# A change to a kernel

A Trainium2 kernel in raw Bass. Each change is traced through the code before it is run; then its result is given, and at the end why.

## The inputs

From the reference program:

~~~python
D_MODEL = 1024
BATCH = 1
SEQ = 512
DEPTH = 1
D_BRANCH = 512
N_BRANCHES = 3
EPS = 1e-6
GMLP_CHUNK = 128
GMLP_GROUPS = 4
GMLP_GDIM = D_BRANCH // GMLP_GROUPS
GLA_HEADS = 4
GLA_DK = D_BRANCH // 2 // GLA_HEADS
GLA_DV = D_BRANCH // GLA_HEADS
GLA_GATE_RANK = 16
GLA_GATE_TAU = 16.0
GLA_CHUNK = 64
DSA_HEADS = 4
DSA_HDIM = D_BRANCH // DSA_HEADS
DSA_IDX_HEADS = 4
DSA_IDX_DIM = 64
DSA_QBLOCK = 128
DSA_TOPK_MAX = 256
N_BUCKETS = 32
MAX_DISTANCE = 128
N_GROUPS = 4
EXPERTS_PER_GROUP = 4
N_EXPERTS = N_GROUPS * EXPERTS_PER_GROUP
D_EXPERT = 256
TOPK_IN_GROUP = 2
IN_SIZES = (
    D_BRANCH, D_BRANCH,
    GLA_HEADS * GLA_DK, GLA_HEADS * GLA_DK,
    GLA_HEADS * GLA_DV, GLA_HEADS * GLA_DV,
    GLA_GATE_RANK,
    DSA_HEADS * DSA_HDIM, DSA_HEADS * DSA_HDIM, DSA_HEADS * DSA_HDIM,
    DSA_IDX_HEADS * DSA_IDX_DIM, DSA_IDX_DIM, DSA_IDX_HEADS,
    N_BRANCHES * D_MODEL,
)
N_IN = sum(IN_SIZES)
MIX_WIDTH = D_MODEL
HEAD_DIM = 64
NSA_HEADS = 8
CONV_K = 3
def setup_inputs(seed=0):
    out = dict(first_inputs(seed))
    for name, value in second_inputs(seed + 1).items():
        if name != "x":
            out[name + "_2"] = value
    return out
def setup_inputs(seed=0):
    import zlib
    import numpy as np
    out = dict(_drawn_inputs(seed))
    spreads = {}
    factors = {'gmlp_ln_g': 5.03,
     'gmlp_ln_b': 32.152,
     'gmlp_b_s': 3.288,
     'gla_b_gate': 6.562,
     'gla_norm_g': 3.509,
     'dsa_qnorm_g': 8.0,
     'dsa_knorm_g': 8.0,
     'rel_bias': 2.714,
     'b_branch_gate': 4.902,
     'b_group': 49.258,
     'b_router': 55.357}
    for name, (base, spread) in spreads.items():
        noise = np.random.default_rng([zlib.crc32(name.encode()), seed]).standard_normal(out[name].shape)
        drawn = base * np.exp(spread * noise) if base else spread * noise
        out[name] = __import__('jax').numpy.asarray(drawn.astype(out[name].dtype))
    for name, factor in factors.items():
        out[name] = (out[name] * factor).astype(out[name].dtype)
    return out
~~~

## The kernel

This version passes the check below. Parts that the changes do not touch are left out, as marked.

~~~python
from contextlib import ExitStack
import numpy as np
import concourse.bass as bass
from concourse import mybir
from concourse.alu_op_type import AluOpType as ALU
ACT = mybir.ActivationFunctionType
F32 = mybir.dt.float32
F32R = mybir.dt.float32r
U32 = mybir.dt.uint32
AX = mybir.AxisListType
P = 128
S = 512
ST = S // P
D = 1024
KD = D // P
NEG = -1e30
NOT_ADMITTED = -3e38
PIECE = 16
RAW_SLOTS = 3
SPLIT_SLOTS = 2
PARTS = 4
PART = PIECE // PARTS
BANKS = 6
# ... lines 24 to 27 left out
NCMP = S // 16 - 1
# ... lines 29 to 43 left out
REV = 384
FWD = 1024
VEC = REV + FWD
STREAM = ([(f"mod{n}", 2) for n in range(4)]
          + [("av", 2), ("au", 2), ("mod4", 2), ("gqk0", 1), ("mod5", 2), ("gqk1", 1), ("mod6", 2), ("misc0", 1),
             ("mod7", 2), ("misc1", 1), ("mod8", 2), ("gv0", 1), ("mod9", 2), ("gv1", 1), ("merge0", 6), ("gr", 2),
# ... lines 50 to 56 stand in the diff
for _name, _n in STREAM:
    for _ in range(_n):
        KIND.append("mod" if _name.startswith("mod") else "split")
SPLITS, NSPLITS = offsets({"h1": 8, "ya": 4, "yb": 4, "yc": 4, "merged": 8, "h2": 8,
                           "moe0": 8, "moe1": 8, "moe2": 8, "moe3": 8, "n0": 8, "conv": 4, "nsa": 4,
                           "mem": 8, "n2": 8, "mo": 2, "n4": 8, "ffn0": 8, "ffn1": 8, "ffn2": 6})
FFN_TILES = [8, 8, 6]
def build(nc, stream, xT, memT, cols_d, rows_d, const_d, wsT, gate2_d, relT, onehot, router_d,
          cw1_d, cw2_d, peT, out):
    ctx = ExitStack()
    with ctx:
        sems = {}
        def sem(name):
            if name not in sems:
                sems[name] = ctx.enter_context(nc.semaphore("s_" + name))
            return sems[name]
        def sb(name, shape, dt=F32):
            return ctx.enter_context(nc.sbuf_tensor("b_" + name, shape, dt))
        raw = sb("raw", [P, RAW_SLOTS, PIECE * P])
        whi = sb("whi", [P, SPLIT_SLOTS, PIECE * P], F32R)
        wlo = sb("wlo", [P, SPLIT_SLOTS, PIECE * P], F32R)
        hhi = sb("hhi", [P, KD, S], F32R)
        hlo = sb("hlo", [P, KD, S], F32R)
        ahi = sb("ahi", [P, KD, S], F32R)
        alo = sb("alo", [P, KD, S], F32R)
        X = sb("x", [P, KD, S])
        Y = sb("y", [P, KD, S])
# ... lines 84 to 90 left out
        small = sb("small", [P, 544])
        ARENA = 11264
        arena = sb("arena", [P, ARENA])
        ps = ctx.enter_context(nc.psum_tensor("ps", [P, BANKS + 2, 512], F32))
        vec_d = nc.dram_tensor("bias_vectors", (12, VEC), F32, kind="Internal").ap()
        near_d = nc.dram_tensor("bias_near", (12, P, REV), F32, kind="Internal").ap()
        comp_d = nc.dram_tensor("bias_compressed", (8, NCMP, FWD), F32, kind="Internal").ap()
        def ar(off, n):
            assert off + n <= ARENA, (off, n)
            return arena[:, off:off + n]
        def tiles(ap, n):
            return ap.rearrange("p (a n) -> p a n", a=n)
        Xf = X[:, :, :].rearrange("p k s -> p (k s)")
        Yf = Y[:, :, :].rearrange("p k s -> p (k s)")
# ... lines 105 to 112 left out
        def col(name, i=0, n=1):
            return cols[:, COL[name] + i:COL[name] + i + n]
# ... lines 115 to 126 left out
        rstd = ar(9728, 512)
        tmp = [ar(10240, 512), ar(10752, 512)]
# ... lines 129 to 152 left out
        dq = tiles(ar(2048, 2048), 4)
        dk = tiles(ar(0, 2048), 4)
        dv = tiles(Xf[:, 0:2048], ST)
# ... lines 156 to 159 left out
        bt1 = tiles(Xf[:, 2048:3072], 4)
# ... lines 161 to 164 left out
            return accs[n % 2] if n < 4 else accs[2 + n % 2]
        gate3 = [ar(8192 + 512 * m, 512) for m in range(4)]
        rout = ar(2560, 512)
# ... lines 168 to 175 stand in the diff
        vsw = tiles(ar(5120, 1024), ST)
        cw1 = tiles(ar(6144, 4096), 2)
        chid = ar(3072, 128)
        cw2 = ar(3200, 128)
        pe_s = ar(3328, 16)
# ... lines 181 to 193 stand in the diff
        mv_ = tiles(ar(2560, 512), 2)
        mq = tiles(ar(3072, 1024), 2)
        om = tiles(ar(4096, 1024), 2)
        p3 = [ar(5120, 512), ar(5632, 512), ar(6144, 512), ar(6656, 512)]
        pt3 = [ar(7168, 512), ar(7680, 512), ar(8192, 512)]
        probs = {"dsa": p1, "nsa": p2, "mem": p3}
# ... lines 200 to 206 stand in the diff
        squares = []
        square_base = {}
        adds = [0]
        here = {"piece": -1, "tile": PIECE}
        def mark(ins, *keys):
            marks[0] += 1
            ins.then_inc(sem("matmuls_done"), 1)
            for k in keys:
                done[k] = marks[0]
        jobs1 = [("dsa", T, h, T + 1, (T + 1) * P) for T in range(ST) for h in range(4)]
        jobs2 = []
        for T in reversed(range(ST)):
            n = min(T, 2) + 1
            of_tile = [job for j in range(4) for g in range(2)
                       for job in (("win", T, (j, g), n, n * P), ("sel", T, (j, g), T + 1, (T + 1) * P))]
            for g, at in ((0, 3), (1, 6)):
# ... lines 223 to 228 stand in the diff
        def heads(ap):
            return tiles(ap[:, 0:P], 4)[:, :, 0:NCMP]
# ... lines 231 to 251 stand in the diff
                if here["tile"] == PIECE:
                    here["tile"] = 0
                    here["piece"] += 1
                if here["tile"] % PART == 0:
                    split_part(here["tile"] // PART)
                n, slot = here["tile"], here["piece"] % SPLIT_SLOTS
                here["tile"] += 1
                return slot, n * P
            def piece_over(ins, *keys):
                mark(ins, *keys)
                piece_end.append(marks[0])
            def three(o, ahi_, alo_, bhi_, blo_, start, stop):
                pe.matmul(o, ahi_, bhi_, start=start, stop=False)
                pe.matmul(o, ahi_, blo_, start=False, stop=False)
                return pe.matmul(o, alo_, bhi_, start=False, stop=stop)
            def linear(key, outs, nk, hi, lo, k0, frees, split_key=None, n=S, ready=0):
                outs = list(outs)
                if split_key and 2 * nk == PIECE:
                    here["piece"] += 1
                    slot = here["piece"] % SPLIT_SLOTS
                    o = [open_bank((key, m), frees(m) if callable(frees) else frees) for m in outs[:2]]
                    for k in range(nk):
                        if k >= ready:
                            pe.wait_ge(sem("lo"), SPLITS[split_key] + k - ready + 1)
# ... lines 276 to 283 left out
                    outs, split_key = outs[2:], None
                for m in outs:
                    o = open_bank((key, m), frees(m) if callable(frees) else frees)
                    for k in range(nk):
                        if split_key and m == outs[0]:
                            pe.wait_ge(sem("lo"), SPLITS[split_key] + k + 1)
                        slot, c = weight_tile()
                        ins = three(o[:, 0:n], whi[:, slot, c:c + P], wlo[:, slot, c:c + P],
                                    hi[:, k0 + k, 0:n], lo[:, k0 + k, 0:n], k == 0, k == nk - 1)
                        keys = [(key, m)] if k == nk - 1 else []
# ... lines 294 to 297 left out
            def rest_unused(key):
                piece_end.append(done[key])
                here["tile"] = PIECE
            def linear_tokens(key, width, hi, lo, frees, split_key=None, nt=ST):
                per = PIECE * P // width
                o = [open_bank((key, t), frees) for t in range(nt)]
                for k0 in range(0, KD, per):
                    here["piece"] += 1
                    slot = here["piece"] % SPLIT_SLOTS
                    for k in range(k0, k0 + per):
                        if (k - k0) * width % (PART * P) == 0:
                            split_part((k - k0) * width // (PART * P))
                        if split_key:
                            pe.wait_ge(sem("lo"), SPLITS[split_key] + k + 1)
                        for t in range(nt):
                            c = (k - k0) * width
                            ts = slice(t * P, t * P + P)
                            ins = three(o[t][:, 0:width], hi[:, k, ts], lo[:, k, ts],
                                        whi[:, slot, c:c + width], wlo[:, slot, c:c + width],
                                        k == 0, k == KD - 1)
                            if t == nt - 1 and k == k0 + per - 1:
# ... lines 319 to 326 stand in the diff
                                    start=k == 0, stop=k == n - 1)
                    mark(ins, *([key] if k == n - 1 else []))
                    squares.append(marks[0])
            def norm_product(key, n):
# ... lines 331 to 334 left out
                o = open_bank(key, "mean_square_read")
                mark(pe.matmul(o[:, :], ones, sq[0], start=True, stop=True), key)
                squares.extend([marks[0]] * n)
            def mod_products(lo_, hi_):
                for n in range(lo_, hi_):
                    pe.wait_ge(sem("mod_used"), 2 * n + 2)
                    o = open_bank(("mod", n), "mod_read")
# ... lines 342 to 384 left out
            def merge(n, hi, lo, k0, split_key, between=()):
                step = dict(between)
                for half in range(2):
# ... lines 388 to 392 left out
                    if half == 0:
                        pe.wait_ge(sem("lo"), SPLITS[split_key] + 4)
# ... lines 395 to 447 left out
            def index_products(T):
                for h in range(4):
                    r = slice(64 * (h % 2), 64 * (h % 2) + 64)
                    o = open_bank(("idx", T, h), "index_read")
                    mark(pe.matmul(o[:, 0:(T + 1) * P], iq[r, h // 2, T * P:(T + 1) * P], ik[r, 0:(T + 1) * P],
                                   start=True, stop=True), ("idx", T, h))
            for a in range(2):
                linear("dq", range(2 * a, 2 * a + 2), KD, hhi, hlo, 0, "dq_read")
                for h in (2 * a, 2 * a + 1):
                    norm_sum(("sum_og", h), 1)
            index_products(1)
            linear("dk", range(2), KD, hhi, hlo, 0, "dk_read")
            index_products(2)
            linear("dk", range(2, 4), KD, hhi, hlo, 0, "dk_read")
            index_products(3)
            linear_tokens("dv", 512, hhi, hlo, "dv_read")
            def qk_norms(h):
                norm_sum(("sum_dq", h), 1)
                norm_sum(("sum_dk", h), 1)
                if h == 0:
# ... lines 468 to 479 stand in the diff
                        pe.wait_ge(sem(name + "_probs"), n + 1)
                        o = open_bank((name + "T", n), name + "_probsT")
                        pb = probs[name][n % len(probs[name])]
                        for j in range(nt):
                            c, wj = (32 * j, NCMP) if kind == "cmp" else (j * P, P)
                            ins = pe.transpose(o[0:wj, j * P:(j + 1) * P], pb[:, c:c + wj], ident)
                        mark(ins, (name + "T", n))
                    if i > TLAG:
# ... lines 488 to 494 stand in the diff
            def dsa_logits(o, job):
                _, T, h, nt, w = job
                return pe.matmul(o[:, 0:w], dq[:, h, T * P:(T + 1) * P], dk[:, h, 0:w], start=True, stop=True)
            def dsa_values(o, job, pt):
                _, T, h, nt, w = job
# ... lines 500 to 503 left out
            linear(("gate", 2), range(3), KD, hhi, hlo, 0, "gate_read")
            pe.wait_ge(sem("rstd_used"), 1 + 4 + 8)
            attention(jobs1, "dsa", dsa_logits, dsa_values, lambda job: ("dsa_out", job[1]), "dsa_out_read")
            linear(("gate", 2), range(3, 4), KD, hhi, hlo, 0, "gate_read")
            pe.wait_ge(sem("lo"), SPLITS["yc"] + 4)
            linear(("up", 2), range(4), 4, ahi, alo, 0, "up_read")
            linear(("gate", 2), range(4, KD), KD, hhi, hlo, 0, "gate_read")
# ... lines 511 to 535 left out
            o = open_bank("combT", "combT_read")
            for T in range(ST):
                ins = pe.transpose(o[0:16, T * P:(T + 1) * P], scol[:, T * 16:(T + 1) * 16], ident)
            mark(ins, "combT")
            pe.wait_ge(sem("combT_read"), 1)
            for g in range(EXPERTS // EPG):
# ... lines 542 to 546 left out
                    expert_weight(e)
                linear(("ed", g), range(KD), KD, ahi, alo, 0, "ed_read", f"moe{g}")
            norm_product("sum_n0", KD)
# ... lines 550 to 555 stand in the diff
                o = open_bank(("pe", i), "pe_read")
                mark(pe.matmul(o[:, 0:1], pe_acc[:, i * P:(i + 1) * P], ones[:, 0:1], start=True, stop=True), ("pe", i))
            pe.wait_ge(sem("pairs_in"), 16 * 8)
            for i, src in enumerate((kc2, vc2)):
                o = open_bank(("hid", i), "chid")
                for m in range(PIECE):
                    ins = pe.matmul(tiles(o[:, 0:64], 2)[:, :, 0:NCMP], cw1[:, i, m * P:(m + 1) * P],
# ... lines 563 to 568 stand in the diff
                ins = pe.matmul(o[64 * g:64 * g + 64, 0:NCMP], cw2[:, 0:64], chid[:, g * 32:g * 32 + NCMP],
                                start=True, stop=True)
            mark(ins, "kcmp")
            o = open_bank("vcmp", "vcmp_read")
            for g in range(2):
# ... lines 574 to 584 stand in the diff
                ins = pe.transpose(o[:, T * P:T * P + 32], glf[0:32, T * P:(T + 1) * P], ident[0:32, 0:32])
            mark(ins, "glT")
            def nsa_logits(o, job):
                kind, T, (j, g), nt, w = job
                r = slice(64 * g, 64 * g + 64)
                if kind == "cmp":
                    for j in range(4):
                        pe.matmul(o[:, 32 * j:32 * j + NCMP], q2[r, j, T * P:(T + 1) * P], kcmp[r, 0:NCMP],
                                  start=True, stop=False)
                        rb = slice(64 * g, 64 * g + NCMP)
                        ins = pe.matmul(o[:, 32 * j:32 * j + NCMP], bct[rb, j, T * P:(T + 1) * P],
# ... lines 596 to 598 left out
                return pe.matmul(o[:, 0:w], q2[r, j, T * P:(T + 1) * P], key[r, j0 * P:j0 * P + w],
                                 start=True, stop=True)
            def nsa_values(o, job, pt):
                kind, T, (j, g), nt, w = job
# ... lines 603 to 612 left out
                                    pt[:, n * P:(n + 1) * P], start=first and n == 0, stop=kind == "sel" and j == 3 and n == nt - 1)
                return ins
            pe.wait_ge(sem("q2_read"), 4)
# ... lines 616 to 622 stand in the diff
            linear("wout2", range(2, KD), KD, ahi, alo, 0, "wout2_read")
            linear("memk", range(2), KD, hhi, hlo, 0, "memk_read", "mem", n=MEM)
            norm_product("sum_w2", KD)
            linear_tokens("memv", 256, hhi, hlo, "memv_read", nt=2)
            norm_sum("sum_n2", KD)
            linear("memq", range(2), KD, hhi, hlo, 0, "memq_read", "n2")
            def mem_logits(o, job):
                _, T, h, nt, w = job
                r = slice(64 * (h % 2), 64 * (h % 2) + 64)
                return pe.matmul(o[:, 0:w], mq[r, h // 2, T * P:(T + 1) * P], mk[r, h // 2, :], start=True, stop=True)
            def mem_values(o, job, pt):
                _, T, h, nt, w = job
# ... lines 635 to 643 left out
            pe.wait_ge(sem("lo"), SPLITS["mo"] + 2)
# ... lines 645 to 654 left out
        def bank(key, w=512):
            return ps[:, bank_of[key], 0:w]
        def finished(eng, key):
            eng.wait_ge(sem("matmuls_done"), done[key])
# ... lines 659 to 667 left out
        def _(act):
# ... lines 669 to 675 left out
            def run(ins, name, wait=False):
                count[name] = count.get(name, 0) + 1
                ins.then_inc(sem(name), 1)
                if wait:
                    act.wait_ge(sem(name), count[name])
            def squares_of(n, src, ready=None, width=S):
                log_exp_table()
                for k in range(n):
                    i = count.get("squares", 0)
                    if i >= 2:
                        act.wait_ge(sem("matmuls_done"), squares[i - 2])
                    if ready:
                        act.wait_ge(sem(ready[0]), ready[1] + k)
                    run(nc.scalar.activation(sq[i % 2][:, 0:width], src(k), ACT.Square), "squares")
# ... lines 690 to 698 left out
            def rstd_of(key, dim, width=S, slot=0):
                n = count.get("rstd", 0)
                log_exp_table()
                finished(act, key)
                last_use = n if slots[-1:] == [slot] else n - 1
                slots.append(slot)
                if last_use > 0:
                    act.wait_ge(sem("rstd_used"), last_use)
                dst = rstds[slot][:, 0:width]
                run(nc.scalar.activation(dst, bank(key, width), ACT.Ln, bias=eps, scale=1.0 / dim),
                    "mean_square_read", True)
                run(nc.scalar.activation(dst, dst, ACT.Exp, scale=-0.5), "rstd")
            def hi_of(key, i, dst, src=None, bias=None, ready=None, free=None):
                n = SPLITS[key] + i
                assert n == count.get("hi", 0), (key, i, count.get("hi"))
                if ready:
                    act.wait_ge(sem(ready[0]), ready[1])
                else:
                    act.wait_ge(sem("unsplit"), UNSPLIT[key] + i + 1)
                if free:
                    finished(act, free)
                src = tmp[n % 2] if src is None else src
                if bias is None:
                    run(nc.scalar.activation(dst, src, ACT.Copy), "hi")
                else:
                    run(nc.scalar.activation(dst, src, ACT.Identity, bias=bias), "hi")
            def evacuate(key, dst, name, func=ACT.Copy, scale=1.0, bias=0.0, w=512, src=None):
                finished(act, key)
                src = bank(key, w) if src is None else src
                if func != ACT.Copy:
                    table[0] = None
                run(nc.scalar.activation(dst, src, func, scale=scale, bias=bias), name)
# ... lines 731 to 755 left out
            act.wait_ge(sem("lo"), SPLITS["h1"] + KD)
# ... lines 757 to 773 left out
            act.dma_start(near_d[:, :, 0:REV - 1], bass.AP(tensor=vec_d.tensor, offset=vec_d.offset,
                                                           ap=[[VEC, 12], [0, P], [1, REV - 1]])).then_inc(sem("near_out"), 16)
# ... lines 776 to 778 left out
            act.wait_ge(sem("lo"), SPLITS["ya"] + 4)
# ... lines 780 to 824 left out
            act.wait_ge(sem("lo"), SPLITS["yb"] + 4)
            act.wait_ge(sem("near_out"), 16)
            for h in range(4):
                src = bass.AP(tensor=near_d.tensor, offset=near_d.offset + h * P * REV + 127, ap=[[REV - 1, P], [1, 256]])
                act.dma_start(bt1[:, h, :], src).then_inc(sem("bias1_in"), 16)
# ... lines 830 to 835 left out
            def qk_squares(h):
                squares_of(1, lambda k: dq[:, h, :])
                squares_of(1, lambda k: dk[:, h, :])
            def qk_rstds(h):
                rstd_of(("sum_dq", h), P, slot=0)
                rstd_of(("sum_dk", h), P, slot=1)
# ... lines 842 to 847 left out
            gates(1, range(2, 4))
            qk_rstds(2)
            qk_squares(3)
# ... lines 851 to 857 stand in the diff
                        n = i - TLAG
                        kind, T, h, nt, w = jobs[n]
                        ring = probsT[name]
                        if n >= len(ring):
                            finished(act, (name + "V", n - len(ring)))
                        rows_ = NCMP if kind == "cmp" else P
                        evacuate((name + "T", n), ring[n % len(ring)][0:rows_, 0:nt * P], name + "_probsT",
                                 src=ps[0:rows_, bank_of[(name + "T", n)], 0:nt * P])
                    if i < len(jobs):
                        kind, T, h, nt, w = jobs[i]
                        st = stat[:, 4 * (i % 4):4 * (i % 4) + 4]
                        pb = probs[name][i % len(probs[name])]
                        if kind != "cmp":
                            act.wait_ge(sem(name + "_max"), sum(job[0] != "cmp" for job in jobs[:i + 1]))
                        if kind == "cmp":
                            act.wait_ge(sem(name + "_logits_read"), i + 1)
                            run(nc.scalar.activation(heads(pb), heads(pb), ACT.Exp), name + "_exp")
                        elif kind == "mem":
                            run(nc.scalar.activation(pb[:, 0:w], bank((name, i), w), ACT.Exp, bias=st[:, 0:1],
                                                     accum_out=st[:, 2:3]), name + "_logits_read")
                        else:
                            run(nc.scalar.activation(pb[:, 0:w], pb[:, 0:w], ACT.Exp, bias=st[:, 0:1],
                                                     accum_out=st[:, 2:3]), name + "_exp")
# ... lines 881 to 886 stand in the diff
                evacuate(("dsa_out", T), tmp[n % 2], "dsa_out_read")
                t4 = tmp[n % 2].rearrange("p (h t) -> p h t", h=4)
                hi_of("yc", T, ahi[:, 0:4, T * P:(T + 1) * P], src=t4, ready=("dsa_out_read", T + 1))
            gates(2, range(3))
            attention(jobs1, "dsa", dsa_out)
            finished(act, ("dsa_out", ST - 1))
            act.wait_ge(sem("dsa_probs"), len(jobs1))
            act.dma_start(X[:, :, :], xT).then_inc(sem("x_in"), 16)
            act.wait_ge(sem("lo"), SPLITS["yc"] + 4)
            gates(2, range(3, KD))
            for k in range(KD):
                hi_of("merged", k, hhi[:, k, :], src=Y[:, k, :], free=(("gate", 2), 7))
# ... lines 899 to 901 left out
            rstd_of("sum_h2", D)
# ... lines 903 to 910 left out
            for g in range(EXPERTS // EPG):
                for e in range(EPG * g, EPG * g + EPG):
# ... lines 913 to 918 left out
                    evacuate(("comb", e), combs[e % 2], "comb_read")
                    for m in range(2):
                        i = 2 * (e % EPG) + m
                        hi_of(f"moe{g}", i, ahi[:, i, :], free=(("ed", g - 1), 7) if g else None)
# ... lines 923 to 925 left out
            rstd_of("sum_n0", D)
            for k in range(KD):
                hi_of("n0", k, hhi[:, k, :])
            act.wait_ge(sem("lo"), SPLITS["n0"] + KD)
            act.dma_start(cw1[:, :, :], cw1_d).then_inc(sem("comp_in"), 16)
            act.dma_start(cw2, cw2_d).then_inc(sem("comp_in"), 16)
            act.dma_start(pe_s, peT).then_inc(sem("comp_in"), 16)
            act.wait_ge(sem("comp_out"), 16)
            for h in range(8):
# ... lines 935 to 940 stand in the diff
            for i, dst in enumerate((kc2, vc2)):
                for g in range(2):
                    r = slice(64 * g, 64 * g + 64)
                    act.dma_start(dst[0:64, g, :], kcvc[r, i, :]).then_inc(sem("pairs_in"), 16)
                    act.dma_start(dst[64:128, g, 0:S - 1], kcvc[r, i, 1:S]).then_inc(sem("pairs_in"), 16)
            for m in range(2):
# ... lines 947 to 952 stand in the diff
            for i in range(2):
                finished(act, ("hid", i))
                src = ps[:, bank_of[("hid", i)], 0:64].rearrange("p (g n) -> p g n", g=2)[:, :, 0:NCMP]
                dst = chid[:, 64 * i:64 * i + 64].rearrange("p (g n) -> p g n", g=2)[:, :, 0:NCMP]
                run(nc.scalar.activation(dst, src, ACT.Gelu_apprx_tanh, bias=pos_hid[:, i:i + 1]), "chid")
# ... lines 958 to 983 stand in the diff
            for k in range(4):
                hi_of("nsa", k, ahi[:, 4 + k, :])
            finished(act, ("nsa_out", ST - 1))
            act.dma_start(memx, memT).then_inc(sem("mem_in"), 16)
            for k in range(2):
                evacuate(("wout2", k), Y[:, k, :], "wout2_read")
            act.wait_ge(sem("mem_in"), 16)
            squares_of(KD, lambda k: memx[:, k, :], width=MEM)
            rstd_of("sum_mem", D, MEM)
            for k in range(KD):
                hi_of("mem", k, hhi[:, k, 0:MEM], src=tmp[(SPLITS["mem"] + k) % 2][:, 0:MEM])
            for k in range(KD):
                if k >= 2:
                    evacuate(("wout2", k), Y[:, k, :], "wout2_read")
# ... lines 998 to 1010 left out
            def mem_out(T):
                evacuate(("mem_out", T), om[:, :, T * P:(T + 1) * P], "mem_out_read",
                         src=bank(("mem_out", T), 256).rearrange("p (a t) -> p a t", a=2))
# ... lines 1014 to 1042 left out
        def _(dve):
            count = {}
            def run(ins, name="step", wait=True):
                count[name] = count.get(name, 0) + 1
                ins.then_inc(sem("dve_" + name if name == "step" else name), 1)
                if wait:
                    dve.wait_ge(sem("dve_" + name if name == "step" else name), count[name])
            V = nc.vector
            def lo_of(key, i, dst, dst_hi, src=None, bias=None):
                n = SPLITS[key] + i
                assert n == count.get("lo", 0)
                dve.wait_ge(sem("hi"), n + 1)
                src = tmp[n % 2] if src is None else src
                hi32 = dst_hi.bitcast(F32)
                if bias is None:
                    run(V.tensor_tensor(dst, src, hi32, ALU.subtract), "lo")
                else:
                    run(V.scalar_tensor_tensor(dst, src, bias, hi32, op0=ALU.add, op1=ALU.subtract), "lo")
            def split(key, n, produce, hi, lo, k0=0, bias=None, w=S):
                for i in range(n + 1):
                    if i < n:
                        produce(i, tmp[(SPLITS[key] + i) % 2][:, 0:w])
                    if i:
                        j = i - 1
                        lo_of(key, j, lo[:, k0 + j, 0:w], hi[:, k0 + j, 0:w], tmp[(SPLITS[key] + j) % 2][:, 0:w],
                              bias(j) if bias else None)
# ... lines 1069 to 1076 left out
            def wait_rstd():
                count["norms"] = count.get("norms", 0) + 1
                dve.wait_ge(sem("rstd"), count["norms"])
            def normed(n, src, g, w=S):
                def produce(i, dst):
                    run(V.scalar_tensor_tensor(dst, src(i), g(i), rstd[:, 0:w], op0=ALU.mult, op1=ALU.mult),
                        "unsplit")
                    if i == n - 1:
                        run(V.memset(small[:, 360:361], 0.0), "rstd_used")
                return produce
# ... lines 1087 to 1163 left out
            for n in range(8):
                c_ = slice(n * P, (n + 1) * P)
                run(V.tensor_tensor_scan(bcum[:, c_], ones, edec[:, c_], 0.0, ALU.mult, ALU.add), wait=n == 7)
# ... lines 1167 to 1291 left out
            def attention(jobs, name, bias_of, gate_of=None, after=None):
# ... lines 1293 to 1347 left out
            def with_bias(bt, scale, o, pb, nt, sem_name):
# ... lines 1349 to 1444 left out
            for g in range(EXPERTS // EPG):
# ... lines 1446 to 1453 left out
                for k in range(KD):
# ... lines 1455 to 1457 left out
                    else:
                        run(V.tensor_tensor(Y[:, k, :], bank((("ed", g), k)), Y[:, k, :], ALU.add), "ed_read")
                    if g == EXPERTS // EPG - 1:
                        run(V.scalar_tensor_tensor(X[:, k, :], Y[:, k, :], mod[:, 40 + k:41 + k], X[:, k, :],
                                                   op0=ALU.mult, op1=ALU.add), "ffn1_added")
                        add_squares_behind("sum_n0", k)
            def norm_gain(n):
                return lambda k: col("norms", 8 * n + k)
            wait_rstd()
            split("n0", KD, normed(KD, lambda k: X[:, k, :], norm_gain(0)), hhi, hlo)
            dve.wait_ge(sem("comp_in"), 16 * 3)
            for m in range(PIECE):
                for i in range(2):
                    a_, w_ = pe_acc[:, i * P:(i + 1) * P], cw1[:, i, m * P:(m + 1) * P]
                    if m == 0:
                        run(V.tensor_scalar(a_, w_, pe_s[:, 0:1], None, ALU.mult))
# ... lines 1474 to 1493 stand in the diff
                kind, T, (j, g), nt, w = job
                with_bias(bt2[:, 4 * g + j, :], 1.0, o, pb, nt, "nsa_logits_read")
                if kind == "win" and nt == 3:
                    run(V.tensor_tensor(pb[:, 0:P], pb[:, 0:P], band, ALU.add))
            def nsa_gate(job):
                kind, T, (j, g), nt, w = job
                if kind == "cmp":
                    return glt[:, T, 12 * g:12 * g + 10:3]
# ... lines 1502 to 1508 stand in the diff
                wait_rstd()
                for k in range(KD):
                    t = tmp[k % 2]
                    run(V.scalar_tensor_tensor(t, Y[:, k, :], col("norms", 8 * n + k), rstd, op0=ALU.mult, op1=ALU.mult),
                        "rstd_used" if k == KD - 1 else "step")
                    run(V.tensor_tensor(X[:, k, :], X[:, k, :], t, ALU.add), name)
            wait_rstd()
            split("mem", KD, normed(KD, lambda k: memx[:, k, :], lambda k: col("mem_norm", k), MEM), hhi, hlo, w=MEM)
# ... lines 1517 to 1520 left out
            split("n2", KD, normed(KD, lambda k: X[:, k, :], norm_gain(2)), hhi, hlo)
            attention(jobs3, "mem", None)
            for k in range(2):
                lo_of("mo", k, alo[:, k, :], ahi[:, k, :], om[:, k, :])
# ... lines 1525 to 1566 left out
        def _(sp):
# ... lines 1568 to 1570 left out
            for i, kind in enumerate(KIND):
# ... lines 1572 to 1574 left out
                if i == 3 * RAW_SLOTS + 2:
                    sp.dma_start(Yf[0:33, 2048:2060], relT).then_inc(sem("tables_in"), 16)
                    sp.dma_start(Yf[0:33, 2060:2060 + VEC], onehot).then_inc(sem("tables_in"), 16)
# ... lines 1578 to 1626 left out
def layout(x):
# ... lines 1628 to 1630 left out
    cut = np.cumsum(sizes)[:-1]
# ... lines 1632 to 1655 left out
    q, kc, vc, ks, vs, kw, vw, gl, cb, cc, cx = np.split(
        z["w_in_2"], np.cumsum((512,) + (128,) * 6 + (24, 512, 512))[:], axis=1)
    q = q.reshape(D, 2, 4, 64).transpose(0, 2, 1, 3).reshape(D, 512)
    parts["kcvc"] = [moving_tiles(kc), moving_tiles(vc)]
    parts["kskw"] = [moving_tiles(ks), moving_tiles(kw)]
    parts["vsvw"] = [moving_rows(np.concatenate([vs, vw], 1))]
    parts["conv"] = [moving_tiles(w[:, j * P:(j + 1) * P]) for j in range(4) for w in (cc, cx, cb)]
    parts["q"] = [moving_tiles(q)]
    parts["gl"] = [moving_tiles(np.concatenate([gl, np.zeros((D, 2 * P - 24), np.float32)], 1))]
    wo2 = z["w_out_2"]
    wo2 = np.concatenate([wo2[512:], wo2[:512].reshape(2, 4, 64, D).transpose(1, 0, 2, 3).reshape(512, D)], 0)
    parts["wout2"] = [moving_tiles(wo2)]
# ... lines 1668 to 1707 left out
def kernel(**inputs):
# ... lines 1709 to 1713 left out
    for name in _ORDER:
        a = np.ascontiguousarray(laid[name])
        arrays[f"in_{name}"] = a
        args.append(nc.dram_tensor(f"in_{name}", a.shape, mybir.dt.from_np(a.dtype), kind="ExternalInput").ap())
    args.append(nc.dram_tensor("out_0", (P, KD, S), F32, kind="ExternalOutput").ap())
# ... lines 1719 to 1722 left out
~~~

## The check

Each version is built for the chip and then run in the instruction-level simulator with its race detector on. The run must end, and the outputs must be finite and agree with the reference within bounds. A version can fail by a data race, a semaphore race, a deadlock, NaN or inf, wrong values, a read of memory that it has not written, or a refusal by the build. The simulator fills memory that was never written with NaN and refuses most reads of bytes that still belong to an earlier tile.

## Change 1, to the kernel above

~~~diff
--- before.py
+++ after.py
@@ -50,7 +50,7 @@
              ("dq", 2), ("dk", 2), ("dv", 2), ("mod10", 2), ("merge1a", 2), ("mod11", 2), ("merge1b", 4),
              ("merge2", 6), ("wout", 4)]
           + [(f"moe{g}", 12) for g in range(4)]
-          + [("kcvc", 1), ("kskw", 1), ("vsvw", 1), ("conv", 6), ("q", 2), ("gl", 1), ("wout2", 4),
+          + [("kcvc", 1), ("kskw", 1), ("vsvw", 1), ("q", 2), ("gl", 1), ("conv", 6), ("wout2", 4),
              ("memk", 1), ("memv", 1), ("memq", 1), ("memo", 1), ("ffn0", 12), ("ffn1", 12), ("ffn2", 9)])
 NPIECES = sum(n for _, n in STREAM)
 KIND = []
@@ -168,8 +168,8 @@
         combT = arena[0:16, 0:512]
         sil = [ar(512, 512), ar(1024, 512)]
         combs = [ar(1536, 512), ar(2048, 512)]
-        kc2 = ar(0, 1024).rearrange("p (g t) -> p g t", g=2)
-        vc2 = ar(1024, 1024).rearrange("p (g t) -> p g t", g=2)
+        kc2 = Yf[:, 0:1024].rearrange("p (g t) -> p g t", g=2)
+        vc2 = Yf[:, 1024:2048].rearrange("p (g t) -> p g t", g=2)
         kcvc = tiles(ar(2048, 1024), 2)
         ks2 = ar(4096, 512)
         kw2 = ar(4608, 512)
@@ -181,13 +181,13 @@
         pe_acc = ar(3344, 256)
         vcmp = small[0:NCMP, 216:344]
         convc = ar(8192, 512)
-        convo = tiles(ar(6144, 2048), 4)
-        glf = ar(8192, 512)
+        convo = tiles(ar(2048, 2048), 4)
+        glf = ar(10240, 512)
         q2 = tiles(ar(0, 2048), 4)
-        bt2 = tiles(ar(2048, 2048), 8)
-        bct = Yf[:, 0:2048].rearrange("p (j t) -> p j t", j=4)
-        p2 = [ar(8192, 512), ar(10240, 512), ar(10752, 512), rstd]
-        pt2 = [ar(8704, 512), ar(9216, 512), Yf[:, 2048:2560]]
+        bt2 = tiles(alo[:, 4:8, :].bitcast(F32).rearrange("p k s -> p (k s)"), 8)
+        bct = ahi[:, 4:8, :].bitcast(F32)
+        p2 = [Yf[:, 512 * n:512 * n + 512] for n in range(4)]
+        pt2 = [Yf[:, 512 * n:512 * n + 512] for n in range(4, 7)]
         onsa = tiles(ar(6144, 2048), 4)
         memx = tiles(ar(0, 2048), 8)
         mk = tiles(ar(2048, 512), 2)
@@ -200,7 +200,9 @@
         probsT = {"dsa": pt1, "nsa": pt2, "mem": pt3}
         done = {}
         marks = [0]
-        opened = []
+        bank_groups = {"main": list(range(BANKS)), "out": [BANKS, BANKS + 1], "side": []}
+        turn = {"main": 0, "out": 0, "side": 0}
+        released_by = {}
         bank_of = {}
         handed = {}
         piece_end = []
@@ -223,6 +225,12 @@
                 of_tile.insert(at, ("cmp", T, (0, g), 4, NCMP))
             jobs2 += of_tile
         jobs3 = [("mem", T, h, 2, MEM) for T in range(ST) for h in range(4)]
+        CONV_STEPS = 12 * KD
+        def conv_steps_by(i):
+            return min(CONV_STEPS, 2 * KD + -(-(i + 1) * (CONV_STEPS - 2 * KD) // 58))
+        conv_over = [min(i for i in range(72) if conv_steps_by(i) >= KD * (m + 1)) for m in range(12)]
+        CONV_SUM = conv_over[-1] + 4
+        CONV_SPLIT = CONV_SUM + 2
         last_job = {name: {job[1]: i for i, job in enumerate(jobs)}
                     for name, jobs in (("dsa", jobs1), ("nsa", jobs2), ("mem", jobs3))}
         TLAG = 3
@@ -231,21 +239,19 @@
         block = ctx.enter_context(nc.Block())
         @block.tensor
         def _(pe):
-            def open_bank(key, frees):
-                n = len(opened)
-                if n >= BANKS:
-                    pe.wait_ge(sem(opened[n - BANKS][0]), opened[n - BANKS][1])
+            def open_bank(key, frees, group="main"):
+                b = bank_groups[group][turn[group] % len(bank_groups[group])]
+                turn[group] += 1
+                if b in released_by:
+                    pe.wait_ge(sem(released_by[b][0]), released_by[b][1])
                 handed[frees] = handed.get(frees, 0) + 1
-                opened.append((frees, handed[frees]))
-                bank_of[key] = n % BANKS
-                return ps[:, n % BANKS, :]
-            def open_output(key, frees):
-                n = handed.get(frees, 0)
-                if n >= 2:
-                    pe.wait_ge(sem(frees), n - 1)
-                handed[frees] = n + 1
-                bank_of[key] = BANKS + n % 2
-                return ps[:, BANKS + n % 2, :]
+                released_by[b] = frees, handed[frees]
+                bank_of[key] = b
+                return ps[:, b, :]
+            def share_banks(**groups):
+                bank_groups.update(groups)
+                for group in groups:
+                    turn[group] = 0
             def split_part(part):
                 pe.wait_ge(sem("weights_split"), PARTS * here["piece"] + part + 1)
             def weight_tile():
@@ -319,8 +325,8 @@
                                 piece_over(ins, *([(key, t)] if k == KD - 1 else []))
                             elif k == KD - 1:
                                 mark(ins, (key, t))
-            def norm_sum(key, n, width=S):
-                o = open_bank(key, "mean_square_read")
+            def norm_sum(key, n, width=S, group="main"):
+                o = open_bank(key, "mean_square_read", group)
                 for k in range(n):
                     pe.wait_ge(sem("squares"), len(squares) + 1)
                     ins = pe.matmul(o[:, 0:width], ones, sq[len(squares) % 2][:, 0:width],
@@ -468,12 +474,14 @@
                     mod_products(10, 12)
             merge(1, ahi, alo, 4, "yb", {(0, 0): lambda: qk_norms(0), (0, 2): lambda: qk_norms(1),
                                          (0, 4): lambda: qk_norms(2), (1, 0): lambda: qk_norms(3)})
-            def attention(jobs, name, logits, values, out_key, out_open):
+            def attention(jobs, name, logits, values, out_key, out_open, beside=None):
                 outs = {}
                 for i in range(len(jobs) + TLAG + 1):
                     if i < len(jobs):
                         o = open_bank((name, i), name + "_logits_read")
                         mark(logits(o, jobs[i]), (name, i))
+                    if beside:
+                        beside(i)
                     if 0 <= i - TLAG < len(jobs):
                         n = i - TLAG
                         kind, T, h, nt, w = jobs[n]
@@ -488,7 +496,7 @@
                         n = i - TLAG - 1
                         key = out_key(jobs[n])
                         if key not in outs:
-                            outs[key] = open_output(key, out_open)
+                            outs[key] = open_bank(key, out_open, "out")
                         pe.wait_ge(sem(name + "_probsT"), n + 1)
                         ins = values(outs[key], jobs[n], probsT[name][n % len(probsT[name])])
                         mark(ins, key, (name + "V", n))
@@ -550,6 +558,9 @@
             linear("kcvc", range(2), KD, hhi, hlo, 0, "kcvc_read", "n0")
             linear("kskw", range(2), KD, hhi, hlo, 0, "kskw_read")
             linear_tokens("vsvw", 256, hhi, hlo, "vsvw_read")
+            linear("q2", range(4), KD, hhi, hlo, 0, "q2_read")
+            linear("gl", range(1), KD, hhi, hlo, 0, "gl_read")
+            rest_unused(("gl", 0))
             pe.wait_ge(sem("comp_in"), 16 * 3)
             pe.wait_ge(sem("pe_sum"), 2)
             for i in range(2):
@@ -563,6 +574,27 @@
                                     src[:, :, 2 * m:2 * m + 16 * (NCMP - 1) + 1:16],
                                     start=m == 0, stop=m == PIECE - 1)
                 mark(ins, ("hid", i))
+            conv_out, conv_at = [None], [0]
+            def conv_steps(upto):
+                while conv_at[0] < upto:
+                    m, k = divmod(conv_at[0], KD)
+                    conv_at[0] += 1
+                    if k == 0:
+                        conv_out[0] = open_bank(("conv", m), "cc_read" if m % 3 == 0 else "conv_read", "side")
+                    slot, c = weight_tile()
+                    ins = three(conv_out[0], whi[:, slot, c:c + P], wlo[:, slot, c:c + P], hhi[:, k, :], hlo[:, k, :],
+                                k == 0, k == KD - 1)
+                    keys = [("conv", m)] if k == KD - 1 else []
+                    if here["tile"] == PIECE:
+                        piece_over(ins, *keys)
+                    elif keys:
+                        mark(ins, *keys)
+            def conv_beside(i):
+                conv_steps(conv_steps_by(i))
+                if i == CONV_SUM:
+                    norm_sum("sum_conv", 4, group="side")
+            share_banks(main=[0, 1, 2, 3, 4], out=[6], side=[5, 7])
+            conv_steps(KD)
             pe.wait_ge(sem("chid"), 2)
             o = open_bank("kcmp", "kcmp_read")
             for g in range(2):
@@ -574,11 +606,7 @@
                 ins = pe.matmul(o[0:NCMP, g * 64:g * 64 + 64], chid[:, 64 + g * 32:64 + g * 32 + NCMP],
                                 cw2[:, 64:128], start=True, stop=True)
             mark(ins, "vcmp")
-            linear("conv", range(12), KD, hhi, hlo, 0, lambda m: "cc_read" if m % 3 == 0 else "conv_read")
-            norm_sum("sum_conv", 4)
-            linear("q2", range(4), KD, hhi, hlo, 0, "q2_read")
-            linear("gl", range(1), KD, hhi, hlo, 0, "gl_read")
-            rest_unused(("gl", 0))
+            conv_steps(2 * KD)
             pe.wait_ge(sem("gl_read"), 1)
             o = open_bank("glT", "glT_read")
             for T in range(ST):
@@ -616,7 +644,9 @@
             pe.wait_ge(sem("bias_cmp_in"), 16 * 8)
             pe.wait_ge(sem("kcmp_read"), 1)
             pe.wait_ge(sem("vcmp_read"), 1)
-            attention(jobs2, "nsa", nsa_logits, nsa_values, lambda job: ("nsa_out", job[1]), "nsa_out_read")
+            attention(jobs2, "nsa", nsa_logits, nsa_values, lambda job: ("nsa_out", job[1]), "nsa_out_read",
+                      conv_beside)
+            share_banks(main=[0, 1, 2, 3, 4, 5], out=[6, 7], side=[])
             norm_sum("sum_nsa", 4)
             linear("wout2", range(2), KD, ahi, alo, 0, "wout2_read", "nsa", ready=4)
             norm_sum("sum_mem", KD, MEM)
@@ -851,7 +881,7 @@
             gates(1, range(4, 6))
             qk_rstds(3)
             gates(1, range(6, 8))
-            def attention(jobs, name, out_of):
+            def attention(jobs, name, out_of, after=None):
                 log_exp_table()
                 for i in range(len(jobs) + TLAG + 2):
                     if 0 <= i - TLAG < len(jobs):
@@ -881,6 +911,8 @@
                     n = i - TLAG - 2
                     if n >= 0 and last_job[name][jobs[n][1]] == n:
                         out_of(jobs[n][1])
+                    if after:
+                        after(i)
             def dsa_out(T):
                 n = SPLITS["yc"] + T
                 act.wait_ge(sem("lo"), n - 1)
@@ -935,6 +967,10 @@
                 src = bass.AP(tensor=comp_d.tensor, offset=comp_d.offset + h * NCMP * FWD + 480,
                               ap=[[FWD - 16, NCMP], [1, S]])
                 act.dma_start(bct[64 * (h // 4):64 * (h // 4) + NCMP, h % 4, :], src).then_inc(sem("bias_cmp_in"), 16)
+            for h in range(8):
+                src = bass.AP(tensor=near_d.tensor, offset=near_d.offset + (4 + h) * P * REV + 127,
+                              ap=[[REV - 1, P], [1, 256]])
+                act.dma_start(bt2[:, h, :], src).then_inc(sem("bias2_in"), 16)
             for m in range(2):
                 evacuate(("kcvc", m), kcvc[:, m, :], "kcvc_read")
             act.wait_ge(sem("kcvc_read"), 2)
@@ -947,6 +983,9 @@
                 evacuate(("kskw", m), [ks2, kw2][m], "kskw_read")
             for T in range(ST):
                 evacuate(("vsvw", T), vsw[:, T, :], "vsvw_read", w=256)
+            for m in range(4):
+                evacuate(("q2", m), q2[:, m, :], "q2_read", scale=0.125)
+            evacuate(("gl", 0), glf, "gl_read", ACT.Sigmoid)
             for i in range(2):
                 evacuate(("pe", i), pos_hid[:, i:i + 1], "pe_read", w=1)
             act.wait_ge(sem("pe_read"), 2)
@@ -958,26 +997,23 @@
             table[0] = None
             evacuate("kcmp", kcmp[:, 0:NCMP], "kcmp_read", w=NCMP)
             evacuate("vcmp", vcmp, "vcmp_read", src=ps[0:NCMP, bank_of["vcmp"], 0:128])
-            for h in range(8):
-                src = bass.AP(tensor=near_d.tensor, offset=near_d.offset + (4 + h) * P * REV + 127,
-                              ap=[[REV - 1, P], [1, 256]])
-                act.dma_start(bt2[:, h, :], src).then_inc(sem("bias2_in"), 16)
-            for j in range(4):
-                if j:
-                    act.wait_ge(sem("conv_read"), 2 * j - 1)
-                evacuate(("conv", 3 * j), convc, "cc_read")
-            squares_of(4, lambda k: convo[:, k, :], ("conv_out", 1))
-            rstd_of("sum_conv", 512)
-            for k in range(4):
-                hi_of("conv", k, ahi[:, k, :])
-            for m in range(4):
-                evacuate(("q2", m), q2[:, m, :], "q2_read", scale=0.125)
-            evacuate(("gl", 0), glf, "gl_read", ACT.Sigmoid)
+            def conv_read(i):
+                for j in range(4):
+                    if i == conv_over[3 * j] + 1:
+                        if j:
+                            act.wait_ge(sem("conv_read"), 2 * j - 1)
+                        evacuate(("conv", 3 * j), convc, "cc_read")
+                if i == CONV_SUM - 1:
+                    squares_of(4, lambda k: convo[:, k, :], ("conv_out", 1))
+                if i == CONV_SUM + 1:
+                    rstd_of("sum_conv", 512)
+                if 0 <= i - CONV_SPLIT < 4:
+                    k = i - CONV_SPLIT
+                    hi_of("conv", k, ahi[:, k, :])
             def nsa_out(T):
                 evacuate(("nsa_out", T), onsa[:, :, T * P:(T + 1) * P], "nsa_out_read",
                          src=bank(("nsa_out", T)).rearrange("p (a t) -> p a t", a=4))
-            act.wait_ge(sem("lo"), SPLITS["conv"] + 4)
-            attention(jobs2, "nsa", nsa_out)
+            attention(jobs2, "nsa", nsa_out, conv_read)
             act.wait_ge(sem("nsa_out_read"), ST)
             squares_of(4, lambda k: onsa[:, k, :])
             rstd_of("sum_nsa", 512)
@@ -1474,20 +1510,29 @@
                     else:
                         run(V.scalar_tensor_tensor(a_, w_, pe_s[:, m:m + 1], a_, op0=ALU.mult, op1=ALU.add),
                             "pe_sum" if m == PIECE - 1 else "step")
-            for j in range(4):
-                finished(dve, ("conv", 3 * j + 1))
-                dve.wait_ge(sem("cc_read"), j + 1)
+            conv_normed = normed(4, lambda k: convo[:, k, :], lambda k: col("gn_conv", k))
+            def conv_product(i):
                 u, y = tmp
-                run(V.tensor_tensor(u, bank(("conv", 3 * j + 1)), convc, ALU.mult), "conv_read")
-                run(V.tensor_scalar(y, u, col("conv_w", j), None, ALU.mult))
-                for t in (1, 2):
-                    run(V.scalar_tensor_tensor(y[:, t:S], u[:, 0:S - t], col("conv_w", 4 * t + j), y[:, t:S],
-                                               op0=ALU.mult, op1=ALU.add))
-                finished(dve, ("conv", 3 * j + 2))
-                run(V.tensor_tensor(convo[:, j, :], bank(("conv", 3 * j + 2)), y, ALU.mult), "conv_read")
-                run(V.memset(small[:, 361:362], 0.0), "conv_out")
-            wait_rstd()
-            split("conv", 4, normed(4, lambda k: convo[:, k, :], lambda k: col("gn_conv", k)), ahi, alo)
+                for j in range(4):
+                    if i == conv_over[3 * j + 1] + 1:
+                        finished(dve, ("conv", 3 * j + 1))
+                        dve.wait_ge(sem("cc_read"), j + 1)
+                        run(V.tensor_tensor(u, bank(("conv", 3 * j + 1)), convc, ALU.mult), "conv_read")
+                        run(V.tensor_scalar(y, u, col("conv_w", j), None, ALU.mult))
+                        for t in (1, 2):
+                            run(V.scalar_tensor_tensor(y[:, t:S], u[:, 0:S - t], col("conv_w", 4 * t + j), y[:, t:S],
+                                                       op0=ALU.mult, op1=ALU.add))
+                    if i == conv_over[3 * j + 2] + 1:
+                        finished(dve, ("conv", 3 * j + 2))
+                        run(V.tensor_tensor(convo[:, j, :], bank(("conv", 3 * j + 2)), y, ALU.mult), "conv_read")
+                        run(V.memset(small[:, 361:362], 0.0), "conv_out")
+                k = i - CONV_SPLIT
+                if k == 0:
+                    wait_rstd()
+                if 0 <= k < 4:
+                    conv_normed(k, tmp[(SPLITS["conv"] + k) % 2])
+                if 0 < k <= 4:
+                    lo_of("conv", k - 1, alo[:, k - 1, :], ahi[:, k - 1, :])
             finished(dve, "glT")
             run(V.tensor_copy(glt, tiles(bank("glT"), ST)[:, :, 0:24]), "glT_read")
             def nsa_bias(job, o, pb):
@@ -1502,7 +1547,7 @@
                 n = (4 * g + j) * 3 + ("cmp", "sel", "win").index(kind)
                 return glt[:, T, n:n + 1]
             dve.wait_ge(sem("bias2_in"), 16 * 8)
-            attention(jobs2, "nsa", nsa_bias, nsa_gate)
+            attention(jobs2, "nsa", nsa_bias, nsa_gate, conv_product)
             wait_rstd()
             split("nsa", 4, normed(4, lambda k: onsa[:, k, :], lambda k: col("gn_nsa", k)), ahi, alo, 4)
             def residual(n, name):
~~~

### Trace

1. The hunks in order:
   - Stream: `q`, `gl` move before `conv`.
   - `kc2`/`vc2` go to Yf 0:2048. `convo` goes to arena 2048:4096, `glf` to 10240:10752, `bt2` to alo[4:8], `bct` to ahi[4:8], and `p2`/`pt2` to Yf 0:3584.
   - `open_bank` gains groups, with a release record per bank. `open_output` is removed.
   - `conv_steps_by`, `conv_over`, `CONV_SUM` and `CONV_SPLIT` are new.
   - `norm_sum` takes a group, and PE attention takes `beside`.
   - `q2`/`gl` products move up. `conv_steps` and `conv_beside` spread conv over attention, with main 0-4, out 6, side 5 and 7.
   - ACT attention takes `after`. The bias DMAs and the `q2`/`gl` evacuations move up. `conv_read(i)` runs inside attention.
   - The DVE conv work becomes `conv_product(i)` inside attention.

2. Stream and pieces. `gl` fills 8 tiles of its piece and `rest_unused` sets `here["tile"] = PIECE`. Conv then takes 96 tiles, which is 6 pieces, and ends with tile 16. `wout2` advances to the next piece from there. The counts agree with `("conv", 6)`.

3. Buffers in Y. Do the probabilities overwrite `kc2` while PE reads it? DVE writes Yf only for job 0, which follows the `hid` marks on PE's queue, and `matmuls_done` counts in that order. The last readers of Y before them were DVE's own, and ACT waits for `SPLITS["n0"] + KD` on `lo` before its DMAs. This closes.

4. `bct` and `bt2`. The last reads of ahi/alo are `ed` products of group 3. DVE reads those banks before it computes n0, and ACT's wait on n0's `lo` covers them. PE waits for `bias_cmp_in` and DVE for `bias2_in` before use. Closed.

5. `glf` is now `tmp[0]`. Does `u` overwrite it too early? DVE executes `finished(dve, "glT")` before attention, so the transposes have read it. ACT writes it after n0's `lo` reads. It lies just past cw1 (6144 to 10240), so no overlap.

6. `convo` covers `kcvc`, `chid`, `cw2` and `pe_acc`. Its first write follows `finished(dve, ("conv", 2))`. That is later in PE order than `hid`, `kcmp` and `vcmp`, and PE had waited for all of `pairs_in`. Nothing is left to read there.

7. The schedule in numbers. `CONV_STEPS` = 96. `conv_steps_by(0)` = 16 + ceil(80/58) = 18, `conv_steps_by(5)` = 16 + 9 = 25, and `conv_steps_by(57)` = 96. Hence `conv_over[0]` = `conv_over[1]` = 0, `conv_over[2]` = 5, `conv_over[11]` = 57, CONV_SUM = 61 and CONV_SPLIT = 63. The job count is 4 × (16 + 2) = 72, so the last split step, 67, fits the loops.

8. Main banks in attention. The opens run L0 L1 L2 L3 T0 L4 T1 L5. With five banks L4 reuses L0's and L5 reuses L2's. T58 waits for logits 59. Each awaited read belongs to an earlier step, so five banks alone do not lock.

9. Side banks at the start. `share_banks(... side=[5, 7])` sets `turn["side"]` to 0.
   - `conv_steps(KD)` opens conv 0 on bank 5 and records `released_by[5]` = ("cc_read", 1). Its own wait is for an earlier main evacuation, which ACT reaches without conv.
   - `conv_steps(2 * KD)` opens conv 1 on bank 7, formerly released by `dsa_out_read`. It records ("conv_read", 1), and `conv_at[0]` = 16.

10. PE step 0 of attention. It issues the logits of job 0, then `beside(0)` calls `conv_steps(18)`. The loop has 16 < 18, so `divmod(16, 8)` = (2, 0), k == 0. It calls `open_bank(("conv", 2), "conv_read", "side")` with turn 2, which gives bank 5. The line `pe.wait_ge(sem(released_by[b][0]), released_by[b][1])` becomes a wait for `cc_read` >= 1. Who gives that, and can it be given before PE moves?

11. The only increment of `cc_read` is `evacuate(("conv", 3 * j), convc, "cc_read")` inside `conv_read(i)`; the block before attention that held it is removed. For j = 0 the guard is `i == conv_over[3 * j] + 1`, so i == 1. ACT calls it through `if after: after(i)` at the end of its loop body.

12. ACT's road to that call. Step 0 handles job 0, whose logits PE has issued, and `conv_read(0)` emits nothing. Step 1 has `i < len(jobs)`. For T = 3, `of_tile` begins win, sel, win with cmp inserted at 3, so job 1 is `sel`. ACT executes `act.wait_ge(sem(name + "_max"), ...)` with value 2 before the exponent and before `after(1)`.

13. Can `nsa_max` reach 2? DVE's body in attention is left out, but job 1's maximum comes from the logits in the bank opened by `open_bank((name, 1), ...)`. PE issues those at its step 1. PE is still at step 0, behind the wait of step 10. MATMULs start and complete in program order, as the Trainium skill states on its TensorE page, so the logits of job 1 cannot pass that wait.

14. The circle: PE waits for `cc_read` 1, ACT reaches that evacuation only after `nsa_max` 2, DVE needs the logits of job 1, and PE issues those after its wait. Could DVE free it? `conv_product(1)` itself waits for `cc_read` 1, and it never increments that semaphore. No engine is outside the circle with the missing increment.

15. Is the value possibly met by an older count? `handed["cc_read"]` is 1 for conv 0, the first user, and the semaphore stands at 0. The wait is real.

16. A middle trip. Conv 3 opens at step 5 on bank 7 and needs `conv_read` 1, given at DVE step 1, four steps behind. At the end, `sum_conv` opens at step 61 on bank 5, waiting for conv 10's read. ACT's squares at step 60 need `conv_out` from DVE step 58. Those trips have slack; the first one has less than none.

17. The moved buffers and the piece order close. The bank wait at step 0 depends on no timing, and it precedes any output. The forecast is a hang at the first step of the nsa attention, on every schedule.

Verdict before the run: it deadlocks (chance of passing: 4 in 100).

### Result

The version deadlocked.

~~~text
DeadlockException: Deadlock detected!
simulate(): machine quiescent with 27 timeline(s) still parked — deadlock:
  core 0 I-10439: parked on SemWait { wait: SyncWait { sync_type: semaphore, id: 207, ant_name: Some("s_nsa_max"), wait_mode: sem_ge_imm, wait_value: Some(2), wait_reg: None }, receive_overhead_ns: 8 }
  core 0 I-13423: parked on SemWait { wait: SyncWait { sync_type: semaphore, id: 102, ant_name: Some("s_matmuls_done"), wait_mode: sem_ge_imm, wait_value: Some(380), wait_reg: None }, receive_overhead_ns: 7 }
[cut]
~~~

## Trying a fix

Steps 10 to 14 found this. I-10439, at `s_nsa_max` 2, is ACT before job 1's exponent; I-13423, at `s_matmuls_done` 380, is likely DVE awaiting job 1's logits. The cut list should hold PE's `cc_read` wait. Conv 0 is finished earlier, so its evacuation belongs before attention.

~~~diff
--- before.py
+++ after.py
@@ -999,8 +999,7 @@
             evacuate("vcmp", vcmp, "vcmp_read", src=ps[0:NCMP, bank_of["vcmp"], 0:128])
             def conv_read(i):
-                for j in range(4):
+                for j in range(1, 4):
                     if i == conv_over[3 * j] + 1:
-                        if j:
-                            act.wait_ge(sem("conv_read"), 2 * j - 1)
+                        act.wait_ge(sem("conv_read"), 2 * j - 1)
                         evacuate(("conv", 3 * j), convc, "cc_read")
                 if i == CONV_SUM - 1:
@@ -1014,4 +1013,5 @@
                 evacuate(("nsa_out", T), onsa[:, :, T * P:(T + 1) * P], "nsa_out_read",
                          src=bank(("nsa_out", T)).rearrange("p (a t) -> p a t", a=4))
+            evacuate(("conv", 0), convc, "cc_read")
             attention(jobs2, "nsa", nsa_out, conv_read)
             act.wait_ge(sem("nsa_out_read"), ST)
~~~

ACT now gives `cc_read` 1 before attention, needing only conv 0, which PE issues before `kcmp`. Later side-bank trips are releases from an earlier step: conv 3 opens at 5 after DVE step 1, conv 5 at 17 after ACT step 11. The `hid` readers of cw1 under `convc` have finished. The moved buffers and DVE's left-out attention have never run this far; a hidden use of `tmp` is the main remaining risk. Chance of passing: 80 in 100.

The patched version passed the check.

The pass confirms the missing release and clears the forecast's worry about a hidden use of `tmp` in the simulator; the patched version was not run on a chip. The patch cures the fault. "needing only conv 0" omits ACT's queue, where `evacuate("vcmp", ...)` comes first. It gives up placing that one evacuation inside attention; by the printed lines a guard for j = 0 at step 0 would be another place. The `s_matmuls_done` reading rests on DVE's left-out body.

## Why change 1 failed

The deciding rule comes from the code: a wait must not depend on an increment queued behind work that the waiter issues later.

Before the change, all conv products and ACT's four evacuations came before attention, so no release of a conv bank stood behind its logits.

A chip would hang too: the waits are real instructions, and the Trainium skill's PSUM page keeps ScalarE and VectorE queues strict FIFO and matmuls in program order.

The trace in hindsight. The forecast of a hang was right. Steps 10 to 12 decided it: bank 5 reopened at PE step 0, with its release behind ACT's wait at step 1.

Step 13 rests on DVE's attention body, which is left out, and infers its need for job 1's logits. The printed message confirms ACT's side and fits DVE's; PE's own wait is not among its printed lines. Step 3's "only for job 0" is too narrow: DVE writes `p2`, and so Yf, for later jobs too, all of them after the `hid` marks.

To carry over. When work is interleaved into a loop through step-numbered callbacks, follow every engine to the step that reopens each reused bank or buffer, step 0 first, and check that the release does not stand behind anything that the waiting engine issues after its wait. Include the work done before the loop in the table of steps.
